# A change to a kernel

A Trainium2 kernel in raw Bass. Each change is traced through the code before it is run; then its result is given, and at the end why.

## The inputs

From the reference program:

~~~python
D_MODEL = 1024
BATCH = 1
SEQ = 256
DEPTH = 2
HEAD_DIM = 64
ROT_DIM = HEAD_DIM // 4
ROPE_THETA = 500000.0
NORM_EPS = 1e-6
NEG_INF = -1e30
MOBA_HEADS = 8
MOBA_BLOCK = 256
MOBA_TOPK = 3
MOBA_Q_CHUNK = 32
NSA_HEADS = 8
NSA_KV_HEADS = 2
NSA_GROUP = NSA_HEADS // NSA_KV_HEADS
NSA_CMP_LEN = 32
NSA_CMP_STRIDE = 16
NSA_CMP_HIDDEN = 256
NSA_SEL_BLOCK = 64
NSA_SEL_TOPK = 16
NSA_WINDOW = 512
NSA_Q_CHUNK = 32
NSA_FORCE = 1e4
DIFF_HEADS = 8
DIFF_QK_DIM = HEAD_DIM
DIFF_V_DIM = 2 * HEAD_DIM
DIFF_Q_CHUNK = 128
FFN_HIDDEN = -(-8 * D_MODEL // (3 * 256)) * 256
MOBA_W = MOBA_HEADS * HEAD_DIM
NSA_Q_W = NSA_HEADS * HEAD_DIM
NSA_KV_W = 3 * 2 * NSA_KV_HEADS * HEAD_DIM
NSA_GATE_W = 3 * NSA_HEADS
SPARSE_IN = 3 * MOBA_W + NSA_Q_W + NSA_KV_W + NSA_GATE_W
SPARSE_SPLITS = [MOBA_W, 2 * MOBA_W, 3 * MOBA_W, 3 * MOBA_W + NSA_Q_W, 3 * MOBA_W + NSA_Q_W + NSA_KV_W]
SPARSE_OUT = MOBA_W + NSA_Q_W
DIFF_OUT = DIFF_HEADS * DIFF_V_DIM
DEPTH_2 = 1
GRID_W = 64
EPS = 1e-6
def setup_inputs(seed=0):
    out = dict(first_inputs(seed))
    for name, value in second_inputs(seed + 1).items():
        if name != "x":
            out[name + "_2"] = value
    return out
def setup_inputs(seed=0):
    import zlib
    import numpy as np
    out = dict(_drawn_inputs(seed))
    spreads = {}
    factors = {'attn_norm': 3.66,
     'moba_q_norm': 8.0,
     'moba_k_norm': 8.0,
     'nsa_q_norm': 8.0,
     'nsa_k_norm': 8.0,
     'nsa_cmp_pos': 6.029,
     'diff_q_norm': 7.973,
     'diff_k_norm': 8.0,
     'diff_out_norm': 4.986,
     'ctx_2': 2.796,
     'c_ctx_2': 4.506,
     'ada_b_2': 3.192,
     'norm_g_2': 5.607,
     'dn_norm_g_2': 8.0,
     'final_g_2': 2.799}
    for name, (base, spread) in spreads.items():
        noise = np.random.default_rng([zlib.crc32(name.encode()), seed]).standard_normal(out[name].shape)
        drawn = base * np.exp(spread * noise) if base else spread * noise
        out[name] = jnp.asarray(drawn.astype(out[name].dtype))
    for name, factor in factors.items():
        out[name] = (out[name] * factor).astype(out[name].dtype)
    return out
~~~

## The kernel

This version passes the check below. Parts that the changes do not touch are left out, as marked.

~~~python
import math
from contextlib import ExitStack
import concourse.bass as bass
import numpy as np
from concourse import mybir
ALU = mybir.AluOpType
ACT = mybir.ActivationFunctionType
AX = mybir.AxisListType
F32 = mybir.dt.float32
F32R = mybir.dt.float32r
I32 = mybir.dt.int32
U32 = mybir.dt.uint32
P = 128
# ... lines 14 to 16 left out
TT = S // P
# ... lines 18 to 26 left out
HEADS = 8
# ... lines 28 to 35 left out
DN_HEADS = 8
# ... lines 37 to 55 left out
    def sb(self, name, shape, dtype=F32):
        return self.stack.enter_context(self.nc.sbuf_tensor(f"{self.name}_{name}", shape, dtype))
# ... lines 58 to 150 left out
        to = self.slot(j)[:, 0:self.sources[j].shape[-1]]
# ... lines 152 to 157 left out
def ring_slots(st, name, columns, ring=3):
# ... lines 159 to 174 left out
def opening(nc, k, ins, weights, gains, bias_row, feed):
    with Stage(nc, "open") as st:
# ... lines 177 to 186 left out
        ss = st.sb("ss", [P, TT])
# ... lines 188 to 190 left out
        pos_loaded, x_loaded, c_loaded, gains_loaded, b_loaded, filled, freq_set, reduced, tables, dve_done = (
            st.sem(n) for n in ("pos_loaded", "x_loaded", "c_loaded", "gains_loaded", "b_loaded", "filled",
# ... lines 193 to 208 left out
        def _(sp):
# ... lines 210 to 219 left out
            for to, of in gains:
                sp.dma_start(to, of.partition_broadcast(P)).then_inc(gains_loaded, 16)
# ... lines 222 to 280 left out
        def _(dve):
# ... lines 282 to 306 left out
            dve.tensor_scalar(ss[:], ss[:], 1.0 / D, EPS, ALU.mult, ALU.add).then_inc(mean_ready, 1)
            dve.wait_ge(gains_loaded, 16 * len(gains))
            for t in range(TT):
                step(dve.tensor_tensor(h[:, t, :], x[:, t, :], gains[0][0], ALU.mult))
            dve.wait_ge(root_ready, 1)
            step(dve.reciprocal(ss[:], ss[:]))
            for t in range(TT):
                step(dve.tensor_scalar(h[:, t, :], h[:, t, :], ss[:, t:t + 1], None, ALU.mult))
# ... lines 315 to 343 left out
        def _(act):
# ... lines 345 to 351 left out
            for t in range(TT):
                act.activation(h[:, t, :], x[:, t, :], ACT.Square, accum_out=ss[:, t:t + 1]).then_inc(squared, 1)
            act.wait_ge(mean_ready, 1)
            act.activation(ss[:], ss[:], ACT.Sqrt).then_inc(root_ready, 1)
# ... lines 356 to 358 left out
def normed(nc, k, name, x, g, shift, scale, out_t=None, row=None, loads=(), feeds=()):
    with Stage(nc, name) as st:
        h = st.sb("h", [P, TT, D])
        gs = st.sb("gs", [P, D])
        ss = st.sb("ss", [P, TT])
# ... lines 364 to 384 left out
        def _(act):
            for t in range(TT):
                act.activation(h[:, t, :], x[:, t, :], ACT.Square, accum_out=ss[:, t:t + 1]).then_inc(squared, 1)
            act.wait_ge(mean_ready, 1)
            act.activation(ss[:], ss[:], ACT.Sqrt).then_inc(root_ready, 1)
# ... lines 390 to 403 left out
        def _(dve):
# ... lines 405 to 412 left out
            def scaled_gain():
                if sums is None:
                    return done.at(dve.scalar_tensor_tensor(gs[:], scale, 1.0, g, ALU.add, ALU.mult))
                for half in range(2):
                    cols = slice(half * CW, (half + 1) * CW)
                    dve.wait_ge(sums.summed, half + 1)
                    at = done.at(dve.scalar_tensor_tensor(gs[:, cols], sums.psum[:, half, :], 1.0, g[:, cols], ALU.add,
                                                          ALU.mult))
                return at
            def mean():
                dve.wait_ge(squared, TT)
                dve.tensor_scalar(ss[:], ss[:], 1.0 / D, EPS, ALU.mult, ALU.add).then_inc(mean_ready, 1)
# ... lines 425 to 433 left out
            done.wait(done.at(dve.reciprocal(ss[:], ss[:])))
            for n, (t, half) in enumerate(groups):
# ... lines 436 to 438 left out
                dve.scalar_tensor_tensor(h[:, t, cols], h[:, t, cols], ss[:, t:t + 1],
# ... lines 440 to 539 left out
                beside.zero(pool)
        @block.tensor
        def _(pe):
            if sums:
                sums.sum(pe)
            for n, (j, t) in enumerate(jobs):
                width = chunks[j][2]
                if j:
                    pe.wait_ge(w_split, PIECES + j)
                if n >= 4 and residual is not None:
                    pe.wait_ge(scaled, n - 3)
                if n >= 4 and residual is None:
                    pe.wait_ge(taken if n % 2 == 0 else moved, n // 2 - 1)
                bank = psum[:, n % 4, 0:width]
                for c in range(KT):
                    if n == 0 and c % 2 == 0:
                        pe.wait_ge(w_split, c // 2 + 1)
                        if h_t is not None:
                            pe.wait_ge(h_split, c // 2 + 1)
                    cols, tokens = slice(c * width, (c + 1) * width), slice(t * P, (t + 1) * P)
                    pe.matmul(bank, h_hi[:, c, tokens], w_hi[:, j % 2, cols], start=(c == 0), stop=False)
                    pe.matmul(bank, h_hi[:, c, tokens], w_lo[:, j % 2, cols], start=False, stop=False)
                    last = pe.matmul(bank, h_lo[:, c, tokens], w_hi[:, j % 2, cols], start=False, stop=(c == KT - 1))
                last.then_inc(product, 1)
        @block.vector
        def _(dve):
            low_w(dve, 0)
            if sums:
                dve.wait_ge(sums.moved, len(sums.jobs))
            for n, (j, t) in enumerate(jobs):
                if t == 0 and j + 1 < len(chunks):
                    low_w(dve, j + 1)
                for m in halves_at(n, len(jobs)):
                    beside.fold(dve, halves[m])
                col, width = chunks[j][1:]
                if residual is None:
                    if n % 2 == 0:
                        dve.wait_ge(product, n + 1)
                        dve.tensor_copy(out[:, t, col:col + width], psum[:, n % 4, 0:width]).then_inc(taken, 1)
                    continue
                x, gate = residual
                dve.wait_ge(product, n + 1)
                if n >= 2:
                    dve.wait_ge(taken, n - 1)
                dve.tensor_tensor(tmp[:, n % 2, 0:width], psum[:, n % 4, 0:width], gate[:, col:col + width],
                                  ALU.mult).then_inc(scaled, 1)
                dve.wait_ge(scaled, n + 1)
                dve.tensor_tensor(x[:, t, col:col + width], x[:, t, col:col + width], tmp[:, n % 2, 0:width],
                                  ALU.add).then_inc(taken, 1)
        @block.scalar
        def _(act):
            def high_w(j):
                feed.wait(act, j)
                if j >= 2:
                    act.wait_ge(product, TT * (j - 1))
                for p, cols in enumerate(parts(j)):
                    act.copy(w_hi[:, j % 2, cols], feed.slot(j)[:, cols]).then_inc(w_hi_ready, 1)
                    if j == 0 and h_t is not None:
                        act.copy(h_hi[:, 2 * p:2 * p + 2, :], h_t[:, 2 * p:2 * p + 2, :]).then_inc(h_hi_ready, 1)
            high_w(0)
            if sums:
                sums.move(act)
            for n, (j, t) in enumerate(jobs):
                if t == 0 and j + 1 < len(chunks):
                    high_w(j + 1)
                col, width = chunks[j][1:]
                if residual is None and n % 2 == 1:
                    act.wait_ge(product, n + 1)
                    act.copy(out[:, t, col:col + width], psum[:, n % 4, 0:width]).then_inc(moved, 1)
def project_heads(nc, k, name, chunks, groups, feed, z, ada, fold_slots):
    with Stage(nc, name) as st:
        beside = Modulation(nc, k, st, *ada)
        folds = list(range(ada[2], ada[3]))
        ring = feed.ring
        known = []
        for _, _, _, gain in groups:
            if not any(gain is g for g in known):
                known.append(gain)
        heads = [n // span for _, span, n, _ in groups for _ in range(span)]
        ends, at = {}, -1
        for group in groups:
            at += group[1]
            ends[at] = group
        most = max(heads)
        widest = max(n for _, _, n, _ in groups)
        h_hi, h_lo = k["h_hi"], k["h_lo"]
        w_hi, w_lo = (st.sb(n, [P, 2, KT * WIDE], F32R) for n in ("w_hi", "w_lo"))
        sq = st.sb("sq", [P, TT, most * HEAD])
        ss = st.sb("ss", [P, 2, TT, most])
        gains = st.sb("gains", [P, len(known), HEAD])
        rot = [st.sb(f"rot{i}", [P, TT, widest, HALF]) for i in range(4)]
        banks = 8
        psum = st.ps("psum", [P, banks, CW])
        w_hi_ready, w_split, product, taken, moved, placed = (st.sem(n) for n in (
            "w_hi_ready", "w_split", "product", "taken", "moved", "placed"))
        gains_loaded, squared, summed, mean_ready, root_ready, factor_ready, rotated = (st.sem(n) for n in (
            "gains_loaded", "squared", "summed", "mean_ready", "root_ready", "factor_ready", "rotated"))
        jobs = [(j, t) for j in range(len(chunks)) for t in range(TT)]
        block = st.block()
        def parts(j):
            n = KT * chunks[j][2]
            step = n // PIECES if j == 0 else n
            return [slice(at, at + step) for at in range(0, n, step)]
        def in_heads(v, n):
            return v.rearrange("p t (n d) -> p t n d", n=n)
        def in_banks(j):
            at = TT * j % banks
            return psum[:, at:at + TT, :]
        @block.sync
        def _(sp):
            for g, gain in enumerate(known):
                sp.dma_start(gains[:, g, :], gain.partition_broadcast(P)).then_inc(gains_loaded, 16)
            for j in range(len(chunks)):
                if j >= ring:
                    sp.wait_ge(w_split, PIECES + j - ring)
                    feed.load(sp, j)
                for chunk, slot in zip(folds, fold_slots):
                    if slot == j:
                        beside.load(sp, chunk)
                if j == 0:
                    beside.load_bias(sp)
        @block.gpsimd
        def _(pool):
            beside.zero(pool)
        @block.tensor
        def _(pe):
            for n, (j, t) in enumerate(jobs):
                width = chunks[j][2]
                if j:
                    pe.wait_ge(w_split, PIECES + j)
                if n >= banks:
                    pe.wait_ge(placed, j - banks // TT + 1)
                bank = psum[:, n % banks, 0:width]
                for c in range(KT):
                    if n == 0 and c % 2 == 0:
                        pe.wait_ge(w_split, c // 2 + 1)
                    cols, tokens = slice(c * width, (c + 1) * width), slice(t * P, (t + 1) * P)
                    pe.matmul(bank, h_hi[:, c, tokens], w_hi[:, j % 2, cols], start=(c == 0), stop=False)
                    pe.matmul(bank, h_hi[:, c, tokens], w_lo[:, j % 2, cols], start=False, stop=False)
                    last = pe.matmul(bank, h_lo[:, c, tokens], w_hi[:, j % 2, cols], start=False, stop=(c == KT - 1))
                last.then_inc(product, 1)
        @block.vector
        def _(dve):
            step = InOrder(dve, rotated)
            def low_w(j):
                for p, cols in enumerate(parts(j)):
                    dve.wait_ge(w_hi_ready, p + 1 if j == 0 else PIECES + j)
                    dve.tensor_tensor(w_lo[:, j % 2, cols], feed.slot(j)[:, cols], w_hi[:, j % 2, cols].bitcast(F32),
                                      ALU.subtract).then_inc(w_split, 1)
            def mean(j):
                n = heads[j]
                dve.wait_ge(squared, j + 1)
                if j >= 2:
                    dve.wait_ge(placed, j - 1)
                s = ss[:, j % 2, :, 0:n]
                dve.tensor_reduce(s, in_heads(sq[:, :, 0:n * HEAD], n), AX.X, ALU.add).then_inc(summed, 1)
                dve.wait_ge(summed, j + 1)
                dve.tensor_scalar(s, s, 1.0 / HEAD, EPS, ALU.mult, ALU.add).then_inc(mean_ready, 1)
            def factor(j):
                s = ss[:, j % 2, :, 0:heads[j]]
                dve.wait_ge(root_ready, j + 1)
                dve.reciprocal(s, s).then_inc(factor_ready, 1)
            def rotate(j):
                col, _, n, gain = ends[j]
                at = [g is gain for g in known].index(True)
                v = in_heads(z[:, :, col:col + n * HEAD], n)
                dve.wait_ge(placed, j + 1)
                dve.wait_ge(gains_loaded, 16 * len(known))
                step(dve.tensor_tensor(v, v, gains[:, at, :].unsqueeze(1).unsqueeze(1).broadcast_to([P, TT, n, HEAD]),
                                       ALU.mult))
                narrow = [P, TT, n, HALF]
                t1, t2 = v[:, :, :, 0:HALF], v[:, :, :, HALF:ROT]
                cos = k["cos"][:].unsqueeze(2).broadcast_to(narrow)
                sin = k["sin"][:].unsqueeze(2).broadcast_to(narrow)
                turned = [r[:, :, 0:n, :] for r in rot]
                for r, (a, b) in enumerate(((t1, cos), (t2, sin), (t2, cos), (t1, sin))):
                    dve.tensor_tensor(turned[r], a, b, ALU.mult).then_inc(rotated, 1)
                step.n += 4
                dve.wait_ge(rotated, step.n)
                dve.tensor_tensor(t1, turned[0], turned[1], ALU.subtract).then_inc(rotated, 1)
                dve.tensor_tensor(t2, turned[2], turned[3], ALU.add).then_inc(rotated, 1)
                step.n += 2
                dve.wait_ge(rotated, step.n)
            low_w(0)
            for j in range(len(chunks) + 2):
                if j + 1 < len(chunks):
                    low_w(j + 1)
                if 1 <= j <= len(heads):
                    mean(j - 1)
                if j - 2 in ends:
                    rotate(j - 2)
                if 1 <= j <= len(heads):
                    factor(j - 1)
                if len(heads) <= j < len(chunks):
                    col, width = chunks[j][1:]
                    dve.wait_ge(product, TT * j + 1)
                    dve.tensor_copy(z[:, 0, col:col + width], in_banks(j)[:, 0, 0:width]).then_inc(taken, 1)
                for chunk, slot in zip(folds, fold_slots):
                    if slot == j:
                        beside.fold(dve, chunk)
        @block.scalar
        def _(act):
            def high_w(j):
                feed.wait(act, j)
                if j >= 2:
                    act.wait_ge(product, TT * (j - 1))
                for cols in parts(j):
                    act.copy(w_hi[:, j % 2, cols], feed.slot(j)[:, cols]).then_inc(w_hi_ready, 1)
            def square(j):
                act.wait_ge(product, TT * (j + 1))
                if j >= 1:
                    act.wait_ge(summed, j)
                width = heads[j] * HEAD
                act.activation(sq[:, :, 0:width], in_banks(j)[:, :, 0:width], ACT.Square).then_inc(squared, 1)
            def root(j):
                act.wait_ge(mean_ready, j + 1)
                s = ss[:, j % 2, :, 0:heads[j]]
                act.activation(s, s, ACT.Sqrt).then_inc(root_ready, 1)
            def place(j):
                col, width = chunks[j][1:]
                act.wait_ge(factor_ready, j + 1)
                for t in range(TT):
                    for h in range(heads[j]):
                        cols = slice(h * HEAD, (h + 1) * HEAD)
                        last = act.activation(z[:, t, col + h * HEAD:col + (h + 1) * HEAD], in_banks(j)[:, t, cols],
                                              ACT.Copy, scale=ss[:, j % 2, t, h:h + 1])
                kept = heads[j] * HEAD
                if kept < width:
                    last = act.copy(z[:, :, col + kept:col + width], in_banks(j)[:, :, kept:width])
                last.then_inc(placed, 1)
            high_w(0)
            for j in range(len(chunks) + 2):
                if j + 1 < len(chunks):
                    high_w(j + 1)
                if 1 <= j <= len(heads):
                    square(j - 1)
                if 2 <= j <= len(heads) + 1:
                    place(j - 2)
                if 1 <= j <= len(heads):
                    root(j - 1)
                if len(heads) <= j < len(chunks):
                    col, width = chunks[j][1:]
                    act.wait_ge(product, TT * j + 2)
                    act.copy(z[:, 1, col:col + width], in_banks(j)[:, 1, 0:width]).then_inc(moved, 1)
def compress(nc, k, z, q_t, pc_t, vc, gates, small, w1, w1_loaded, ada):
    G = 2
    N = G * NCMP
    with Stage(nc, "cmp") as st:
        beside = Modulation(nc, k, st, *ada)
        halves = list(range(ada[2], ada[3]))
        L = CMP_LEN // 2
        pos_t, w2, small_loaded = small
        tok_t = st.sb("tok_t", [P, 2, G, S])
        blk = st.sb("blk", [P, 2, L, N])
        hid = st.sb("hid", [P, 2, 2, N])
        kc_t = st.sb("kc_t", [P, G, NCMP])
        sc = st.sb("sc", [P, TT, HEADS, NCMP])
        mx = st.sb("mx", [P, TT, HEADS])
        sm = st.sb("sm", [P, TT, HEADS])
        pt = [st.ps(f"pt{i}", [P, CW]) for i in range(2)]
        ph = st.ps("ph", [P, 2, CW])
        pk = st.ps("pk", [P, CW])
        pv = st.ps("pv", [P, CW])
        psc = st.ps("psc", [P, CW])
        e_sum, turned, tok_ready, blk_ready, hid_ready, small, kv_ready, scored, \
            shifted, exped, gate_e, p_ready, p_turned, p_half, dve_done = (st.sem(n) for n in (
                "e_sum", "turned", "tok_ready", "blk_ready", "hid_ready", "small",
                "kv_ready", "scored", "shifted", "exped", "gate_e", "p_ready", "p_turned", "p_half", "dve_done"))
        sides = (slice(0, HEAD), slice(HEAD, P))
        block = st.block()
        @block.sync
        def _(sp):
            for half in halves[:2]:
                beside.load(sp, half)
            beside.load_bias(sp)
            for half in halves[2:]:
                beside.load(sp, half)
        @block.gpsimd
        def _(pool):
            beside.zero(pool)
        @block.tensor
        def _(pe):
            for kv in range(2):
                for g in range(G):
                    for t in range(TT):
                        col = Z_KV + kv * KV_VALUE + g * HEAD
                        for rows in sides:
                            last = pe.matmul(pt[kv][rows, g * S + t * P:g * S + (t + 1) * P], z[:, t, col:col + HEAD],
                                             k["ident"][:], start=True, stop=True)
                last.then_inc(turned, 1)
            for kv in range(2):
                pe.wait_ge(blk_ready, 4 * (kv + 1))
                pe.wait_ge(w1_loaded[kv], 32)
                for e in range(2):
                    for l in range(L):
                        last = pe.matmul(ph[:, kv, e * N:(e + 1) * N], w1[:, kv, l, e * P:(e + 1) * P],
                                         blk[:, kv, l, :], start=(l == 0), stop=(l == L - 1))
                    last.then_inc(e_sum, 1)
            pe.wait_ge(hid_ready, 2)
            pe.wait_ge(small_loaded, 48)
            for g in range(G):
                for e in range(2):
                    pe.matmul(pk[g * HEAD:(g + 1) * HEAD, 0:NCMP], w2[:, 0, e, :],
                              hid[:, 0, e, g * NCMP:(g + 1) * NCMP], start=(e == 0), stop=(e == 1))
            for g in range(G):
                for e in range(2):
                    last = pe.matmul(pv[0:NCMP, g * HEAD:(g + 1) * HEAD], hid[:, 1, e, g * NCMP:(g + 1) * NCMP],
                                     w2[:, 1, e, :], start=(e == 0), stop=(e == 1))
            last.then_inc(small, 1)
            pe.wait_ge(kv_ready, G + 1)
            for t in range(TT):
                for b in range(HEADS // G):
                    at = (t * HEADS + b * G) * NCMP
                    last = pe.matmul(psc[:, at:at + N], q_t[:, b, t * P:(t + 1) * P],
                                     kc_t[:].rearrange("p g n -> p (g n)"), start=True, stop=True)
            last.then_inc(scored, 1)
            pe.wait_ge(p_ready, 1)
            for quarter in range(4):
                if quarter >= 2:
                    pe.wait_ge(p_half, quarter - 1)
                for h in (2 * quarter, 2 * quarter + 1):
                    for t in range(TT):
                        last = pe.transpose(pt[quarter % 2][0:NCMP, (h % 2) * S + t * P:(h % 2) * S + (t + 1) * P],
# ... lines 863 to 865 left out
        def _(act):
            act.activation(gates[:], z[:, :, Z_GATE:Z_GATE + 3 * HEADS], ACT.Exp, scale=-1.0).then_inc(gate_e, 1)
# ... lines 868 to 924 left out
def sparse_attention(nc, k, z, zt, pc_t, vc, gates, o_t, feeds):
# ... lines 926 to 932 left out
    with Stage(nc, "attn") as st:
# ... lines 934 to 947 left out
        ends = [u for u, pair in enumerate(pairs) if pair[5] != "first"]
# ... lines 949 to 999 left out
        def _(dve):
# ... lines 1001 to 1013 left out
            def scale(u):
# ... lines 1015 to 1026 left out
            for u in range(n_pairs + 1):
                if u < n_pairs:
                    mask(u)
                if u >= 1:
                    scale(u - 1)
        @block.scalar
        def _(act):
# ... lines 1034 to 1046 left out
            def store(u):
                if u in ends:
                    n = ends.index(u)
# ... lines 1050 to 1072 left out
        py = st.ps("py", [P, TT * 2, CW])
# ... lines 1074 to 1212 left out
def fed(st, chunks, slots=None):
    return Feed(st, "in", [source for source, _, _ in chunks], slots or ring_slots(st, "w", KT * WIDE))
def sparse_layer(nc, k, ins, mod, next_mod, gains):
    x = k["x"]
    c = k["silu_c"][:, 0, :]
    with Stage(nc, "l0") as st:
        m = [mod[:, i * D:(i + 1) * D] for i in range(6)]
        with Stage(nc, "l0a") as sa:
# ... lines 1221 to 1223 left out
            with Stage(nc, "l0b") as sb:
# ... lines 1225 to 1234 left out
                with Stage(nc, "l0w") as sf:
                    feed = fed(sf, chunks)
                    opening(nc, k, ins, (ins["ada_w0"], ins["ada_b0"]),
                            [(gains[:, 0:D], ins["attn_norm0"]), (gains[:, D:2 * D], ins["ffn_norm0"])],
# ... lines 1239 to 1262 left out
        feed_forward(nc, k, ins, 0, m, gains[:, D:2 * D], ((ins["ada_w1"], ins["ada_b1"]), [(c, next_mod, 6 * D)], 4, 24),
# ... lines 1264 to 1286 left out
        py = st.ps("py", [P, TT * 2, CW])
# ... lines 1288 to 1423 left out
def head_norm(nc, k, name, o, gain, factor, gate=None, row=None, feeds=()):
    with Stage(nc, name) as st:
        sq = st.sb("sq", [P, TT, D])
        ss = st.sb("ss", [P, TT, HEADS])
# ... lines 1428 to 1444 left out
        def _(act):
# ... lines 1446 to 1448 left out
            act.activation(ss[:], ss[:], ACT.Sqrt).then_inc(root_ready, 1)
# ... lines 1450 to 1452 left out
        def _(dve):
            step = InOrder(dve, dve_done)
            step(dve.tensor_tensor(sq[:], o, o, ALU.mult))
            step(dve.tensor_reduce(ss[:], by_head(sq[:]), AX.X, ALU.add))
            dve.tensor_scalar(ss[:], ss[:], 1.0 / P, EPS, ALU.mult, ALU.add).then_inc(mean_ready, 1)
            dve.wait_ge(loaded, 16)
            step(dve.tensor_scalar(g[:], g[:], factor, None, ALU.mult))
# ... lines 1460 to 1466 left out
            step(dve.reciprocal(ss[:], ss[:]))
            step(dve.tensor_tensor(by_head(o), by_head(o), ss[:].unsqueeze(3).broadcast_to([P, TT, HEADS, P]),
# ... lines 1469 to 1713 left out
def delta_gates(nc, k, ins, h_t, q_t, k_tok, dg):
# ... lines 1715 to 1717 left out
    with Stage(nc, "dngate") as st:
# ... lines 1719 to 1784 left out
        def _(act):
# ... lines 1786 to 1788 left out
            act.activation(parts[:].rearrange("p t v a n -> p (t v a n)"), zero[:].broadcast_to([P, TILES * 3 * P]),
                           ACT.Copy, scale=0.0).then_inc(zeroed, 1)
# ... lines 1791 to 1793 left out
            act.activation(beta[:], beta[:], ACT.Exp, scale=-1.0).then_inc(exp_abs, 1)
# ... lines 1795 to 1797 left out
            act.activation(log_q[:].rearrange("p t h -> p (t h)"), pq[:, 0:TT * DN_HEADS], ACT.Ln, bias=eps[:, 1:2],
                           scale=float(P)).then_inc(norm_logged, 1)
# ... lines 1800 to 1814 left out
        def _(dve):
# ... lines 1816 to 1842 left out
            for d in range(2):
                heads = slice(d * DN_HEADS, (d + 1) * DN_HEADS)
                step(dve.tensor_scalar(len_k[:, :, heads], sum_k[:], -0.5, None, ALU.mult))
                step(dve.tensor_scalar(len_q[:, :, heads], log_q[:], -0.5, None, ALU.mult))
# ... lines 1847 to 1864 left out
def delta_matrices(nc, k, dg, q_t, k_t, at_m, qd):
# ... lines 1866 to 1869 left out
    with Stage(nc, "dnmat") as st:
# ... lines 1871 to 1935 left out
        def _(act):
# ... lines 1937 to 1940 left out
            act.activation(minus[:], pick[:].unsqueeze(2).broadcast_to([P, DH, P]), ACT.Copy, scale=-1.0
# ... lines 1942 to 1948 left out
def delta_inverse(nc, k, at_m):
# ... lines 1950 to 1959 left out
    with Stage(nc, "dninv") as st:
# ... lines 1961 to 2064 left out
        def _(dve):
            dve.tensor_tensor(eye[:], k["ident"][:, 0:BLK], k["ident"][:, BLK:P], ALU.add).then_inc(eye_ready, 1)
            dve.wait_ge(eye_ready, 1)
            for d, g, phase in ticks:
# ... lines 2069 to 2082 left out
                elif phase != "turn":
# ... lines 2084 to 2090 left out
                    for n, heads in enumerate((slice(4, 8), slice(0, 4))):
                        if n and phase < levels - 1:
                            dve.wait_ge(copied[d], 11 * g + 2 + 2 * phase)
                        dve.tensor_tensor(yi[:, d, (phase + 1) % 2, heads, :], powers(d)[:, heads, 1, :],
# ... lines 2095 to 2100 left out
def delta_recurrence(nc, k, dg, q_t, k_t, k_tok, v_tok, inv_t, qd, o):
# ... lines 2102 to 2105 left out
    with Stage(nc, "dnrec") as st:
# ... lines 2107 to 2125 left out
        def factor(what, i):
            t, d, g = jobs[i]
            v = dg[what][:, t, d * DN_HEADS + g * 4:d * DN_HEADS + g * 4 + 4]
            return v.unsqueeze(2).broadcast_to([P, 4, P])
# ... lines 2130 to 2189 left out
        def _(pool):
            for i, (t, d, g) in enumerate(jobs[:LAST]):
                if i >= 2:
                    pool.wait_ge(updated, i - 1)
                pool.tensor_tensor(kd[:, i % 2], k_tok[:, t, g * 4 * P:(g + 1) * 4 * P].rearrange(
                    "p (h s) -> p h s", h=4), factor("exp_rest", i), ALU.mult).then_inc(kd_ready, 1)
# ... lines 2196 to 2198 left out
                pool.tensor_tensor(faded[:, i % 2], state[:, d, g], factor("exp_last", i), ALU.mult
                                   ).then_inc(decayed, 1)
        @block.scalar
        def _(act):
            def weighed(i):
# ... lines 2204 to 2208 left out
                for h in range(4):
                    n = d * DN_HEADS + g * 4 + h
                    last = act.activation(bv[:, i % 2, h, :], v_tok[:, t, (g * 4 + h) * P:(g * 4 + h + 1) * P], ACT.Copy,
                                          scale=dg["beta"][:, t, n:n + 1])
                last.then_inc(bv_ready, 1)
            def recalled_q(i):
# ... lines 2215 to 2220 left out
                for h in range(4):
                    n = d * DN_HEADS + g * 4 + h
                    last = act.activation(tmp[:, outs(i) % 2, h, :], pqs[:, h * P:(h + 1) * P], ACT.Copy,
                                          scale=dg["q_scale"][:, t, n:n + 1])
# ... lines 2225 to 2240 left out
        def _(dve):
            done = Counted(dve, dve_done)
            def right_side(i):
# ... lines 2244 to 2247 left out
                scaled = done.at(dve.tensor_tensor(r, four(pks[:, i % 2, :]), factor("k_scale", i), ALU.mult))
# ... lines 2249 to 2649 left out
def final_norm(nc, ins, x, g, junk, out):
    with Stage(nc, "final") as st:
        ss = st.sb("ss", [P, TT])
# ... lines 2653 to 2663 left out
        def _(act):
            for t in range(TT):
                act.activation(junk, x[:, t, :], ACT.Square, accum_out=ss[:, t:t + 1]).then_inc(squared, 1)
                act.wait_ge(squared, t + 1)
            act.wait_ge(mean_ready, 1)
            act.activation(ss[:], ss[:], ACT.Sqrt).then_inc(root_ready, 1)
        @block.vector
        def _(dve):
            step = InOrder(dve, dve_done)
            dve.wait_ge(squared, TT)
            dve.tensor_scalar(ss[:], ss[:], 1.0 / D, EPS, ALU.mult, ALU.add).then_inc(mean_ready, 1)
            dve.wait_ge(root_ready, 1)
            step(dve.reciprocal(ss[:], ss[:]))
            dve.wait_ge(loaded, 16)
            for t in range(TT):
                dve.scalar_tensor_tensor(x[:, t, :], x[:, t, :], ss[:, t:t + 1], g, ALU.mult,
# ... lines 2680 to 2774 left out
~~~

## The check

Each version is built for the chip and then run in the instruction-level simulator with its race detector on. The run must end, and the outputs must be finite and agree with the reference within bounds. A version can fail by a data race, a semaphore race, a deadlock, NaN or inf, wrong values, a read of memory that it has not written, or a refusal by the build. The simulator fills memory that was never written with NaN and refuses most reads of bytes that still belong to an earlier tile. The race detector takes semaphore waits and drains, with what follows from them, as order. Queue order serves between TensorE's matmuls and transposes, except in the row-tile case below; on another engine it does not order a compute instruction's write after an earlier compute instruction's read, whatever the distance. It also counts as data races, when nothing orders them, two engines on one PSUM bank and 32-partition quadrant, reads included; two matmuls from different row tiles of one tiling mode into one bank and quadrant; and two Pool instructions in which different Q7 cores both read or both write the same 16 partitions, the cores being counted from each operand's start partition. A wait on an engine's compute instruction covers its earlier compute instructions. Most reads of SBUF or PSUM bytes last written under another tensor's name are refused, padding included.

## Change 1, to the kernel above

~~~diff
--- before.py
+++ after.py
@@ -661,6 +661,8 @@
         @block.gpsimd
         def _(pool):
             beside.zero(pool)
+            pool.wait_ge(gains_loaded, 16)
+            pool.tensor_tensor(gains[:, 0, 0:8], gains[:, 0, 0:8], gains[:, 0, 8:16], ALU.pow)
         @block.tensor
         def _(pe):
             for n, (j, t) in enumerate(jobs):
~~~

### Trace

1. The diff has one hunk, in `project_heads`, in the Pool block after `beside.zero(pool)`. It adds `pool.wait_ge(gains_loaded, 16)`. It also adds an in-place `tensor_tensor` with `ALU.pow` whose output and first input are `gains[:, 0, 0:8]` and whose second input is `gains[:, 0, 8:16]`. The semaphore touched is `gains_loaded` and the SBUF buffer is `gains`, `[P, len(known), HEAD]`. No PSUM, no new tile and no new increment are involved.

2. Operand legality. Both inputs and the output are fp32 SBUF, 128 partitions by 8 columns, starting at partition 0, at byte offsets 0 and 32 of row slot 0. With HEAD = 64, columns 0 to 15 lie inside the slot. GpSimd can read and write SBUF, and no PSUM is named. Is `pow` accepted by Pool's tensor_tensor? The Trainium skill does not say. No printed line makes it a refusal, so this remains a small unknown. Space is unchanged.

3. Who writes the bytes read? SP runs `for g, gain in enumerate(known): sp.dma_start(gains[:, g, :], ...).then_inc(gains_loaded, 16)`. The trip g = 0 writes all 64 columns of slot 0, so both operand ranges are written under the name `gains`. The question is whether the added wait stands for that trip.

4. Counts on `gains_loaded`. There is one increment of 16 per distinct gain. The list `known` is deduplicated by `gain is g`, and `rotate` selects a slot with `index(True)`. The existing consumer waits for `16 * len(known)`. The call giving `groups` is left out. The inputs name `moba_q_norm`, `moba_k_norm`, `nsa_q_norm` and `nsa_k_norm`, which fit several distinct gains for these head groups. With four, the increments total 64: DMA 0 would bring 16 and the others would lead to 32, 48 and 64, if they finished in issue order.

5. Does anything impose that order? SP issues all of these DMAs with no wait between them. The page "DMA: Bandwidth & Descriptors" of the Trainium skill states that completion is not FIFO per issuing engine, and that two DMAs in flight on one semaphore can fill each other's counts. So 16 can be met by DMA 1 alone, or by a mix of partial counts from several, while slot 0 is still arriving. With more than one known gain, the wait of 16 is a wait that different increments can meet. DVE's wait for the total does not have this weakness, because it needs every increment.

6. Could `beside.zero(pool)` hide it? It comes earlier on the Pool queue and may take long enough for all loads to land in practice. Its body is left out, and elapsed time is no semaphore order. The printed Pool lines contain no wait on another semaphore that covers the gain loads. The weakness remains for any `len(known)` of at least 2; with exactly one gain it would close.

7. Readers of the modified bytes. `rotate(j)` does `dve.wait_ge(placed, j + 1)`, then `dve.wait_ge(gains_loaded, 16 * len(known))`, then multiplies by `gains[:, at, :]`. The first group's gain is the first entry of `known`, so its `rotate` has at = 0 and reads columns 0 to 7. Does either wait cover Pool? `placed` is incremented by ScalarE after `place`, which waits on `factor_ready`. `gains_loaded` comes only from SP's DMAs. The added Pool instruction has no `then_inc`, and nothing later in the printed block follows it. The question ends in a second fault: Pool's write and DVE's read of `gains[:, 0, 0:8]` are unordered whatever the number of gains.

8. Within the Pool instruction, input one and the output coincide exactly, and each core handles its own 16 partitions. The second input lies 8 columns away and is not overwritten. The preceding zeroing does not touch `gains`, as far as the printed lines tell. No fault is found between the Pool neighbours.

9. Values. The operation replaces eight gains with powers, which would change z through `rotate`'s multiply if it landed first. Factors of 8.0 on the norms make the powers large. Negative bases cannot be settled from the printed inputs. These effects are met after the synchronisation faults. No deadlock arises: 16 is reachable and no other wait depends on Pool's new instruction.

10. Ranking. The wait of 16 on a semaphore shared by several unordered DMAs is met at the start of the stage, before the Pool instruction and well before the first `rotate`. The DVE read against the Pool write is certain but comes later. It would be the first fault only if `known` held a single gain or the detector took the gain DMAs as ordered. The forecast is therefore a semaphore race at the added wait, with the data race on `gains` as the next possibility.

Verdict before the run: it fails with a semaphore race (chance of passing: 2 in 100).

### Result

The version failed with a semaphore race.

~~~text
SemaphoreRace: Pool (I-410) waits for semaphore $140 proj0_gains_loaded >= 16, which can be met by SP (I-370) (incremented it to 16) and also by SP (I-375) (incremented it to 96): on hardware the wait may pass after either.
~~~

## Why change 1 failed

Another version passed the same check. Against the failing version (the hunks that bear on the fault; 6 others are left out):

~~~diff
--- before.py
+++ after.py
@@ -661,8 +661,6 @@
         @block.gpsimd
         def _(pool):
             beside.zero(pool)
-            pool.wait_ge(gains_loaded, 16)
-            pool.tensor_tensor(gains[:, 0, 0:8], gains[:, 0, 0:8], gains[:, 0, 8:16], ALU.pow)
         @block.tensor
         def _(pe):
             for n, (j, t) in enumerate(jobs):
~~~

`for g, gain in enumerate(known)` makes SP issue one DMA per distinct gain, with no wait between them, each ending in `.then_inc(gains_loaded, 16)`. The message shows `proj0_gains_loaded` at 16 after I-370 and at 96 after I-375. 96 / 16 is six DMAs. The added `pool.wait_ge(gains_loaded, 16)` needs only one DMA's worth of counts, so another DMA, or a mix of partial counts, can meet it while slot 0 is still arriving. The message states the rule: the wait may pass after either increment. The DMA skill page agrees that completion is not FIFO per issuing engine, and that two DMAs in flight on one semaphore fill each other's counts.

In the passing kernel the only printed wait on it, `dve.wait_ge(gains_loaded, 16 * len(known))`, asks for all 96, which no subset can reach.

The printed hunk deletes the wait together with the `ALU.pow` instruction, so the fault is cured by removing the consumer, not silenced. The other hunks do not bear on it. On a chip (not run), Pool could read `gains[:, 0, 0:16]` before the data has landed, and the late DMA could overwrite its result. By the skill page this harms a run.

The trace in hindsight. The forecast was right. Step 5 decided it: SP issues the gain DMAs with no wait between them, and the page denies completion order. Step 4's "With four, the increments total 64" was a conditional guess over left-out `groups`; the message gives six and 96, which settles the doubt about a single gain. Step 2's doubt over `pow` is settled as far as the build goes, since a race was reported and no refusal. Step 7's unordered Pool write against the DVE read in `rotate` is sound from the printed lines but was not reported; the passing version lacks it, the Pool write being gone. Step 6 rested on the unprinted body of `beside.zero` and rightly gave it no weight. Step 9's effect on values was not run.

To carry over. When an engine gains a wait on a semaphore that several DMAs in flight increment, check that every increment the threshold does not count is ordered after the wait or after the increments it counts; otherwise the threshold identifies no particular transfer. Then check that later readers of a new in-place write are ordered after it by a wait or a drain, with what follows from them.
